# A change to a kernel

A Trainium2 kernel in raw Bass. Each change is traced through the code before it is run; then its result is given, and at the end why.

## The inputs

From the reference program:

~~~python
D_MODEL = 1024
BATCH = 1
SEQ = 128
DEPTH = 1
DEC_BATCH = 1
DEC_SEQ = 512
PAST_LEN = 256
GRID_W = 64
HG_WIDTH = D_MODEL // 2
HG_DK = 128
HG_HEADS = HG_WIDTH // HG_DK
HG_DV = HG_WIDTH // HG_HEADS
HY_WIDTH = D_MODEL - HG_WIDTH
N_IN = 5 * HG_WIDTH + 3 * HY_WIDTH
CHUNK = 64
CONV_W = 3
D_FF = 2816
HY_BANDS = 16
HY_EMB = 1 + 2 * HY_BANDS
HY_ORDER = 64
HY_TARGET = 1e-2
HY_FAST = 0.3
HY_SLOW = 1.5
EPS = 1e-6
kernel_name = "hybrid_hgrn2_hyena_diffusion_step"
F32 = jnp.float32
_drawn_inputs = setup_inputs
def setup_inputs(seed: int = 0) -> dict:
    key = jax.random.key(seed)
    ks = jax.random.split(key, 32)
    n = lambda k, s, sc: jax.random.normal(k, s, F32) * sc
    D = D_MODEL
    return {
        "x_prompt": n(ks[0], (BATCH, SEQ, D), 1.0),
        "x_sample": n(ks[1], (DEC_BATCH, DEC_SEQ, D), 1.0),
        "state_hgrn": n(ks[2], (DEC_BATCH, DEPTH, 2, HG_HEADS, HG_DK, HG_DV), 0.5),
        "c": n(ks[3], (DEC_BATCH, D), 1.0),
        "c_ctx": n(ks[4], (D,), 1.0),
        "w_in": n(ks[5], (DEPTH, D, N_IN), D ** -0.5),
        "w_out": n(ks[6], (DEPTH, D, D), D ** -0.5),
        "ada_w": n(ks[7], (DEPTH, D, 6 * D), 0.5 * D ** -0.5),
        "ada_b": n(ks[8], (DEPTH, 6 * D), 0.02),
        "norm1_w": 1.0 + n(ks[9], (DEPTH, D), 0.05),
        "norm2_w": 1.0 + n(ks[10], (DEPTH, D), 0.05),
        "hg_lb_fwd": n(ks[11], (DEPTH, HG_WIDTH), 1.0),
        "hg_lb_bwd": n(ks[12], (DEPTH, HG_WIDTH), 1.0),
        "hg_norm_w": 1.0 + n(ks[13], (DEPTH, HG_WIDTH), 0.05),
        "hy_conv_w": n(ks[14], (DEPTH, CONV_W, 3 * HY_WIDTH), 0.6),
        "hy_w1": n(ks[15], (DEPTH, HY_EMB, HY_ORDER), HY_EMB ** -0.5),
        "hy_b1": n(ks[16], (DEPTH, HY_ORDER), 0.1),
        "hy_freq1": 1.0 + n(ks[17], (DEPTH, HY_ORDER), 0.05),
        "hy_w2": n(ks[18], (DEPTH, HY_ORDER, HY_ORDER), HY_ORDER ** -0.5),
        "hy_b2": n(ks[19], (DEPTH, HY_ORDER), 0.1),
        "hy_freq2": 1.0 + n(ks[20], (DEPTH, HY_ORDER), 0.05),
        "hy_w3": n(ks[21], (DEPTH, HY_ORDER, 2 * HY_WIDTH), HY_ORDER ** -0.5),
        "hy_d": n(ks[22], (DEPTH, HY_WIDTH), 1.0),
        "hy_norm_w": 1.0 + n(ks[23], (DEPTH, HY_WIDTH), 0.05),
        "ffn_w_up": n(ks[24], (DEPTH, D, 2 * D_FF), D ** -0.5),
        "ffn_conv_w": n(ks[25], (DEPTH, CONV_W, 2 * D_FF), 0.6),
        "ffn_w_down": n(ks[26], (DEPTH, D_FF, D), D_FF ** -0.5),
        "final_norm_w": 1.0 + n(ks[27], (D,), 0.05),
    }
def setup_inputs(seed=0):
    import zlib
    import numpy as np
    out = dict(_drawn_inputs(seed))
    spreads = {}
    factors = {'state_hgrn': 8.0,
     'norm2_w': 4.025,
     'hg_norm_w': 8.0,
     'hy_b1': 8.0,
     'hy_freq1': 8.0,
     'hy_b2': 7.586,
     'hy_freq2': 8.0,
     'hy_norm_w': 5.827}
    for name, (base, spread) in spreads.items():
        noise = np.random.default_rng([zlib.crc32(name.encode()), seed]).standard_normal(out[name].shape)
        drawn = base * np.exp(spread * noise) if base else spread * noise
        out[name] = __import__('jax').numpy.asarray(drawn.astype(out[name].dtype))
    for name, factor in factors.items():
        out[name] = (out[name] * factor).astype(out[name].dtype)
    return out
~~~

## The kernel

This version passes the check below. Parts that the changes do not touch are left out, as marked.

~~~python
import math
from contextlib import ExitStack
import numpy as np
import concourse.bass as bass
from concourse import mybir
F32 = mybir.dt.float32
F32R = mybir.dt.float32r
U32 = mybir.dt.uint32
U8 = mybir.dt.uint8
ALU = mybir.AluOpType
ACT = mybir.ActivationFunctionType
AX = mybir.AxisListType
P = 128
D = 1024
KD = D // P
TS, TP = 512, 128
T = TS + TP
NT = T // P
# ... lines 19 to 25 left out
HEADS = 4
HW = 512
NC = HW // P
# ... lines 29 to 32 left out
LEVELS = 7
EPS = 1e-6
SCALE = P ** -0.5
# ... lines 36 to 40 left out
SPLITS = 4
# ... lines 42 to 44 left out
for _name, _n in (("c", KD), ("c_ctx", KD), ("norm1", KD), ("norm2", KD), ("ada_b", 6 * KD),
                  ("lb_f", NC), ("lb_b", NC), ("hg_norm", NC), ("hy_d", NC), ("hy_norm", NC),
                  ("hy_conv", 3 * 3 * NC), ("ffn_conv", 3 * 2 * NF),
                  ("b1", 1), ("fr1", 1), ("b2", 1), ("fr2", 1)):
    VEC[_name] = _at
# ... lines 50 to 61 stand in the diff
    if kind == "hy":
        return 5 * HW + (i % 3) * HW + (i // 3) * P
    return {"q": 0, "ff": 1, "fb": 2, "g": 4}[kind] * HW + i * P
FINE = (8, 9)
ADA_BLOCKS = (0, 1, 2, 3, 4, 5, 6, 7, 10, 11)
MIXED = 4 * len(FINE)
ADA1, IV, PROJ, ADA2, WOUT, ADA3 = 8, 4, MIXED - 4 + (len(TILES) - MIXED + 4) // 2, 8, 4, 4
SLOT_IV = ADA1
SLOT_PROJ = SLOT_IV + IV
# ... lines 71 to 77 left out
for _f0, _nf in ROUNDS:
    _counts = [RAW] * _nf + 2 * [min(4, _nf - f) // 2 for f in range(0, _nf, 4)]
    for _n in _counts:
# ... lines 81 to 87 stand in the diff
WOUT_UNITS = [(half, n, p) for half in range(2) for n in range(2) for p in range(2)]
def ffn_halves(r):
# ... lines 90 to 100 stand in the diff
        half, n2, p = WOUT_UNITS[n - UNIT_WOUT]
        return SLOT_WOUT + 2 * n2 + half, p
    return FFN_UNITS[n - UNIT_FFN]
ADA_ORDER = (0, 1, 2, 3, 4, 5, 8, 9, 6, 7, 10, 11)
ADA_EARLY = 4
PIECES = 4
def ada_source(e, q):
    b = ADA_ORDER[e]
    if b in FINE:
# ... lines 110 to 117 stand in the diff
LEAD = 3
# ... lines 119 to 127 stand in the diff
                out += [("ada", e, 2 * j), ("ada", e, 2 * j + 1)]
    return out + [("weight", n) for n in range(UNIT_WOUT + LEAD, NU)]
STREAM = stream()
PLACE = {item: r for r, item in enumerate(STREAM)}
assert len(PLACE) == len(STREAM) == NU + PIECES * len(ADA_ORDER)
def unit_last():
    out, plain, down = [], 0, 0
    def token_major(pairs, name, value):
        nonlocal plain
        for _ in range(pairs - 1):
# ... lines 138 to 145 stand in the diff
    for r, (_, nf) in enumerate(ROUNDS):
        order = ffn_halves(r)
        out.extend(("half_made", made + order.index((u, 1)) + 1) for u in range(2 * nf))
        made += len(order)
        for _ in range(2):
            down += NT
            token_major(nf // 2, "down_made", down)
# ... lines 153 to 155 left out
def constants():
# ... lines 157 to 159 left out
    c["masks"] = np.stack([((i >> (l + 1)) == (j >> (l + 1))) & ((i >> l) != (j >> l))
# ... lines 161 to 189 left out
def ap(t, offset, dims):
    base = t[:]
    return bass.AP(tensor=base.tensor, offset=offset, ap=[base.ap[0], *[list(d) for d in dims]])
def build(nc, io):
# ... lines 194 to 197 left out
    def sem(name):
        if name not in sems:
            sems[name] = ctx.enter_context(nc.semaphore(name))
        return sems[name]
    with ctx:
# ... lines 203 to 205 left out
        h_hi = sb(ctx, "h_hi", [KD, T], F32R)
        h_lo = sb(ctx, "h_lo", [KD, T], F32R)
# ... lines 208 to 247 left out
        vtok = sb(heads_v, "vtok", [NT, HW])
# ... lines 249 to 251 left out
        ut = sb(turned, "ut", [NT, HW])
# ... lines 253 to 258 left out
        masks = sb(hg, "masks", [LEVELS, P], U8)
        KK = sb(hg, "KK", [2, T])
        kc = sb(hg, "kc", [2, T])
        qs = sb(hg, "qs", [T])
# ... lines 263 to 265 left out
        kdiag = kc[:, 1, :]
        scores = sb(hg, "scores", [T])
# ... lines 268 to 274 left out
        hy = ExitStack()
        tab = sb(hy, "tab", [2 * 2 * 2 * 2 * P])
        ptab = sb(hy, "ptab", [2, 2, TP])
        U = sb(hy, "U", [2, 2, 2, HW])
        Up = sb(hy, "Up", [2, HW])
# ... lines 280 to 284 left out
        grow1 = sb(hy, "grow1", [2, D])
        hy.close()
# ... lines 287 to 301 left out
        ps = ctx.enter_context(nc.psum_tensor("ps", [P, 8, 512], F32))
# ... lines 303 to 305 left out
        def banks(b, n=T, off=0):
            return ap(ps, b * 512 + off, [(1, n)])
        def linker(eng, own):
            count = {}
            def link(ins, name=None):
                name = name or own
                count[name] = count.get(name, 0) + 1
                ins.then_inc(sem(name), 1)
                eng.wait_ge(sem(name), count[name])
# ... lines 315 to 319 left out
        def unit_free(eng, n):
            name, value = UNIT_LAST[n]
# ... lines 322 to 330 stand in the diff
        def ada_buffer(e):
            if e >= ADA_EARLY:
# ... lines 333 to 347 stand in the diff
        def y_parts(i):
            return (slice(0, 1), slice(1, 2)) if i == NT - 1 else (slice(0, 2),)
# ... lines 350 to 353 left out
        def _(eng):
# ... lines 355 to 382 left out
            load(ptab_k[:, :, :], io["ptab"][:, 0], "ld_ktab")
# ... lines 384 to 390 left out
            eng.wait_ge(sem("state_stored"), 16 * HEADS)
        @block.gpsimd
        def _(eng):
# ... lines 394 to 398 left out
            def gate_out(which):
                eng.wait_ge(sem("mod_ready"), ADA_ORDER.index(5 + 6 * which) + 1)
# ... lines 401 to 404 left out
            eng.wait_ge(sem("h_split"), KD)
# ... lines 406 to 412 left out
            eng.wait_ge(sem("head_steps"), (HEADS - 1) * STEPS + KTURN + 1)
            eng.wait_ge(sem("scores_taken"), HEADS * 8)
            load(tab[:, :].rearrange("p (a b c d) -> p a b c d", a=2, b=2, c=2), io["utab"], "ld_tab")
            store_state(HEADS - 1)
            eng.wait_ge(sem("head_steps"), HEADS * STEPS)
            load(ptab[:, :, :, :], io["ptab"][:, 1:3], "ld_ptab")
            eng.wait_ge(sem("udft"), 4)
# ... lines 420 to 429 left out
        def _(eng):
            link = linker(eng, "act_own")
            A = nc.scalar.activation
            def split_hi(n):
                if n >= NU:
                    return
                src = arrived(eng, ("weight", n))
                if n >= SPLITS:
                    unit_free(eng, n - SPLITS)
                A(w_hi[:, n % SPLITS, :], src, ACT.Copy).then_inc(sem("hi_ready"), 1)
            def spread(src, pad, half, name):
                if half == 0:
                    A(pad[:, 1:1 + 5 * PADROW].rearrange("p (r c) -> p r c", c=PADROW)[:, :, 0:GRID],
                      src.rearrange("p (r c) -> p r c", c=GRID), ACT.Copy).then_inc(sem(name), 1)
                else:
                    A(pad[:, 1 + 5 * PADROW:1 + PADS].rearrange("p (r c) -> p r c", c=PADROW)[:, :, 0:GRID],
                      src[:, 0:3 * GRID].rearrange("p (r c) -> p r c", c=GRID), ACT.Copy)
                    A(pad[:, 1 + PADS:1 + CONV], src[:, 3 * GRID:HT], ACT.Copy).then_inc(sem(name), 1)
            def ada_row(e):
                eng.wait_ge(sem("ada_used"), 2 * e + 2)
                behind = 1 if e >= ADA_EARLY else 2
                if e >= behind:
                    eng.wait_ge(sem("ada_cols"), e + 1 - behind)
                A(ada_buffer(e), ps[:, ADA_BANK[e], :], ACT.Copy).then_inc(sem("ada_row"), 1)
# ... lines 454 to 469 left out
            A(silu_c[:, :, 1], v("c_ctx", 0, KD), ACT.Silu).then_inc(sem("silu_c"), 1)
# ... lines 471 to 497 left out
            split_hi(0)
            split_hi(1)
            eng.wait_ge(sem("gain_ready"), 1)
            def take_odd(n):
                cs = n % 2
# ... lines 503 to 505 left out
                A(part[:, cs, :], ps[:, 4 + 2 * cs + 1, :], ACT.Copy).then_inc(sem("kodd"), 1)
            for k in range(KD):
                modulate(k)
                if k == 4:
# ... lines 510 to 521 stand in the diff
                    if j:
                        eng.wait_ge(sem("head_steps"), h * STEPS + j)
                    A(kc[:, j % 2, :], ap(KK, 0, [(2 << j, T >> (j + 1)), (T + (1 << j), 2), (1, 1 << j)]),
                      ACT.Copy).then_inc(sem("kc_ready"), 1)
                if j == KTURN:
                    eng.wait_ge(sem("head_steps"), h * STEPS + KTURN + 1)
                    eng.wait_ge(sem("ada_cols"), ADA_EARLY + 2 * h + 2)
                    A(ktok[:, :, :, :], banks(4, 2 * 512), ACT.Copy).then_inc(sem("ktok_ready"), 1)
                if j == OUT:
                    eng.wait_ge(sem("head_steps"), h * STEPS + OUT + 1)
                    A(o_hg[:, h, :], banks(6), ACT.Square).then_inc(sem("osq_ready"), 1)
                if j == NORM:
                    eng.wait_ge(sem("head_steps"), h * STEPS + NORM + 1)
                    A(o_hg[:, h, :], banks(4), ACT.Sqrt, scale=1.0 / P, bias=eps[:, :]).then_inc(sem("rms_ready"), 1)
# ... lines 536 to 542 stand in the diff
                src = ps[:, half_bank(n), 0:HT]
                for unit in ahead(n):
                    split_hi(unit)
                if n in ADA_TURN:
                    ada_row(ADA_TURN[n])
                eng.wait_ge(sem("half_made"), n + 1)
                if kind == "q":
                    if i:
                        eng.wait_ge(sem("head_steps"), (i - 1) * STEPS + DIAG + 1)
                    A(qs[:, c0:c0 + HT], src, ACT.Silu).then_inc(sem("half_free"), 1)
                elif kind == "g":
                    if i:
                        eng.wait_ge(sem("heads_done"), i)
                    A(gs[:, c0:c0 + HT], src, ACT.Silu).then_inc(sem("half_free"), 1)
                elif kind in ("ff", "fb"):
                    d = int(kind == "ff")
                    if i:
                        eng.wait_ge(sem("scores_taken"), (i - 1) * 8 + 8)
                        eng.wait_ge(sem("head_steps"), (i - 1) * STEPS + KTURN + 1)
                    A(TT[0][:, d * T + c0:d * T + c0 + HT], src, ACT.Sigmoid)
                    A(KK[:, 1 - d, c0:c0 + HT], src, ACT.Sigmoid, scale=-1.0).then_inc(sem("half_free"), 1)
                else:
                    at = HY_TILES.index(i)
                    if at < 2:
                        eng.wait_ge(sem("pad_zero"), 1)
                    else:
                        eng.wait_ge(sem("hy_conv"), at - 1)
# ... lines 570 to 578 stand in the diff
                for cs in range(2):
                    n = 2 * m + cs
                    eng.wait_ge(sem("udft"), n + 1)
                    if m:
                        eng.wait_ge(sem("uspec_ready"), n - 1)
                    A(prod[:, cs, 0, :], ps[:, UDFT_BANKS[m][2 * cs + 1], :], ACT.Copy).then_inc(sem("uodd"), 1)
# ... lines 585 to 591 stand in the diff
                    A(x1[:, n, i, :], ps[:, HG_BANKS[(n * NT + i) % 2], :], ACT.Copy).then_inc(sem("raw_taken"), 1)
                for k in range(2):
                    split_hi(UNIT_WOUT + 4 + 2 * n + k)
            for c in range(NC):
# ... lines 596 to 598 left out
                A(ap(zc, 0, [(1, 2), (GRID, ROWS), (2, GRID // 2)]),
                  ps[:, Z_BANKS[c % 2][0], :].rearrange("p (e r c) -> p e r c", e=2, r=ROWS), ACT.Copy,
                  scale=knorm[:, 1, c:c + 1]).then_inc(sem("z_taken"), 1)
                eng.wait_ge(sem("zp_made"), c + 1)
                A(zc[:, TS:T], ps[:, Z_BANKS[c % 2][1], 0:TP], ACT.Copy,
# ... lines 604 to 610 left out
            A(rhy[:, 1, :], rhy[:, 0, :], ACT.Sqrt, scale=1.0 / HW, bias=eps[:, :]).then_inc(sem("rms_ready"), 1)
# ... lines 612 to 614 left out
            def scale_tile(i):
# ... lines 616 to 618 left out
                A(xn[:, i % 2, :].rearrange("p (n c) -> p n c", c=HW), x1[:, :, i, :], ACT.Copy,
                  scale=stat[:, 1, 1, i:i + 1]).then_inc(sem("xn_ready"), 1)
            def modulate_tile(i):
                s = int(i == NT - 1)
                if i >= 2:
                    eng.wait_ge(sem("h_split"), KD + i - 1)
                for k in range(KD // 2 if i in SHARED else KD):
                    if k % 4 == 0:
                        eng.wait_ge(sem("x_turned"), 2 * i + k // 4 + 1)
                    last = A(hf2[:, i % 2, k * P:(k + 1) * P], ps[:, TURN_BANKS[i] + k // 4, k % 4 * P:(k % 4 + 1) * P],
                             ACT.Identity, scale=gain[:, 1, k, s:s + 1], bias=mod[:, 3 * KD + k, s:s + 1])
                last.then_inc(sem("h_full"), 1)
            def take_half(n, t, gv, half):
                eng.wait_ge(sem("half_made"), n + 1)
# ... lines 633 to 658 left out
            for r, (f0, nf) in enumerate(ROUNDS):
                for u, half in ffn_halves(r):
# ... lines 661 to 668 left out
                    elif half:
# ... lines 670 to 672 left out
                        A(a_hi[:, f, :], actf[:, :], ACT.Copy).then_inc(sem("ahi_ready"), 1)
# ... lines 674 to 690 left out
        def _(eng):
            link = linker(eng, "dve_own")
            V = nc.vector
            def split_lo(n):
                if n >= NU:
                    return
                r = PLACE["weight", n]
                eng.wait_ge(sem("hi_ready"), n + 1)
                if n >= SPLITS:
                    unit_free(eng, n - SPLITS)
                V.tensor_tensor(w_lo[:, n % SPLITS, :], raw[:, r % RING, :],
                                w_hi[:, n % SPLITS, :].bitcast(F32), ALU.subtract).then_inc(sem("lo_ready"), 1)
# ... lines 703 to 707 left out
            def split_tile(i):
                buf, cols = hf2[:, i % 2, :].rearrange("p (k t) -> p k t", t=P), slice(i * P, (i + 1) * P)
                eng.wait_ge(sem("h_full"), KD + i + 1)
# ... lines 711 to 745 left out
            def sum_groups(e):
                b = ADA_ORDER[e]
                cols = mod[:, 4 * b:4 * b + 4, :]
                eng.wait_ge(sem("ada_cols"), e + 1)
# ... lines 750 to 791 left out
            def join(n):
                m, cs = 1 - n // 2, n % 2
                eng.wait_ge(sem("kodd"), n + 1)
                even = ps[:, 4 + 2 * cs, :]
                link(V.tensor_tensor(kspec[:, m, 0, cs, :], even, part[:, cs, :], ALU.add))
                first, second = (even, part[:, 0, :]) if cs == 0 else (part[:, 1, :], even)
                link(V.tensor_tensor(kspec[:, m, 1, cs, :], first, second, ALU.subtract), "kspec_ready")
            for k in range(KD):
# ... lines 800 to 802 left out
            for n in range(1, 4):
                if n == 3:
                    eng.wait_ge(sem("kdft"), 4)
                    link(V.tensor_copy(kspec_p[:, :, :], ps[:, 0:2, :]), "kspec_ready")
# ... lines 807 to 813 stand in the diff
                fb = NC * d + h
                link(V.tensor_scalar(t0, t0, bound[:, 4, fb:fb + 1], bound[:, 3, fb:fb + 1], ALU.mult, ALU.add))
                link(V.tensor_scalar(KK[:, d, :], KK[:, d, :], bound[:, 4, fb:fb + 1], None, ALU.mult),
                     "k_next" if d else None)
            def start_head(h):
                link(V.tensor_tensor(kdiag, KK[:, 0, :], KK[:, 1, :], ALU.add))
                if h:
                    eng.wait_ge(sem("head_steps"), (h - 1) * STEPS + OUT + 1)
                link(V.scalar_tensor_tensor(out=QQ[:, :, :], in0=ap(qs, 0, [(0, 2), (1, T)]), scalar=SCALE,
                                            in1=ap(TT[0], 0, [(T, 2), (1, T)]), op0=ALU.mult, op1=ALU.mult), "qk_next")
            def pass_k(h, j):
                if not LEVEL0 <= j < KTURN:
                    return
                l = j - LEVEL0
                s, t = 1 << l, TT[l % 2]
                nb, n = T // (2 * s), T // s
                both = ap(KK, 0, [(2 * s, nb), (T + s, 2), (1, s)])
                eng.wait_ge(sem("kc_ready"), LEVELS * h + l + 1)
                link(V.tensor_tensor(both, both, ap(t, n + 1, [(2, nb), (-n - 1, 2), (0, s)]), ALU.mult), "k_next")
# ... lines 833 to 839 stand in the diff
                s = 1 << l
                nb, n = T // (2 * s), T // s
                t, t2 = TT[l % 2], TT[(l + 1) % 2]
                both = [(2 * s, nb), (T + s, 2), (1, s)]
                eng.wait_ge(sem("head_steps"), h * STEPS + j + 1)
# ... lines 845 to 851 stand in the diff
                for d in range(2):
                    for n in range(3):
                        c = n if d == 0 else 3 - n
                        at = (0, 1, 2)[n] if d == 0 else 2 - n
                        idx = c if d == 0 else c - 1
                        prev = state0[:, d, h, :] if n == 0 else states[:, d, at - 1 if d == 0 else at + 1, :]
                        col = (NT + c) if d == 0 else c
                        link(V.scalar_tensor_tensor(out=states[:, d, at, :], in0=prev, scalar=t7[:, col:col + 1],
# ... lines 860 to 863 left out
            def finish_head(h):
                eng.wait_ge(sem("rms_ready"), h + 1)
                link(V.reciprocal(o_hg[:, h, :], o_hg[:, h, :]))
                link(V.scalar_tensor_tensor(out=o_hg[:, h, :], in0=banks(6), scalar=v("hg_norm", h),
                                            in1=o_hg[:, h, :], op0=ALU.mult, op1=ALU.mult))
                link(V.tensor_tensor(o_hg[:, h, :], o_hg[:, h, :], gs[:, :], ALU.mult), "heads_done")
            def step(h, j):
                if j < KTURN:
                    take_level(h, j)
                elif j == KV:
# ... lines 874 to 880 stand in the diff
            link(V.memset(ap(padm, PAD - 1, [(PAD, 2), (1, 1)]), 0.0), "pad_zero")
            for n in range(NH):
                kind, i = TILES[n // 2]
                if step_at(n):
                    pass_k(*step_at(n))
                for unit in ahead(n):
                    split_lo(unit)
# ... lines 888 to 892 left out
                if n % 2 and kind in ("ff", "fb"):
                    eng.wait_ge(sem("half_free"), n + 1)
                    bound_gates(i, int(kind == "fb"))
                if step_at(n):
# ... lines 897 to 902 stand in the diff
                    taps = [v("hy_conv", (w * 3 + what) * NC + c) for w in range(3)]
                    out = cv[:, :] if what == 1 else x2[:, c, :]
                    conv(padm[:, HY_TILES.index(i) % 2, :], out, taps, "hy_conv")
# ... lines 906 to 908 left out
            eng.wait_ge(sem("state_stored"), 16 * HEADS)
            def join_u(m):
                for cs in range(2):
                    eng.wait_ge(sem("uodd"), 2 * m + cs + 1)
                    even, odd = ps[:, UDFT_BANKS[m][2 * cs], :], prod[:, cs, 0, :]
                    link(V.tensor_tensor(U[:, m, 0, cs, :], even, odd, ALU.add))
                    link(V.tensor_tensor(U[:, m, 1, 1 - cs, :], even, odd, ALU.subtract), "uspec_ready")
# ... lines 916 to 930 left out
            eng.wait_ge(sem("half_made"), NH)
            link(V.tensor_copy(h_hi[:, 0:NC, :], o_hg[:, :, :]))
            link(V.tensor_tensor(h_lo[:, 0:NC, :], o_hg[:, :, :], h_hi[:, 0:NC, :].bitcast(F32), ALU.subtract), "heads_split")
            join_u(1)
            split_lo(UNIT_WOUT + LEAD)
            multiply(0)
            multiply(1)
            eng.wait_ge(sem("up_ready"), 1)
# ... lines 939 to 948 left out
            def split_y(c):
                at = (NC + c) * T
# ... lines 951 to 971 left out
            eng.wait_ge(sem("rms_ready"), HEADS + 1)
# ... lines 973 to 989 left out
            eng.wait_ge(sem("raw_taken"), 2 * NT)
# ... lines 991 to 1035 left out
            for r, (f0, nf) in enumerate(ROUNDS):
                for u, half in ffn_halves(r):
# ... lines 1038 to 1042 left out
                    eng.wait_ge(sem("half_free"), n_half)
# ... lines 1044 to 1072 left out
        def _(eng):
            mm = nc.tensor.matmul
            def split_product(out, lhs, rhs, first, last):
                mm(out, lhs[0], rhs[0], start=first, stop=False)
                mm(out, lhs[0], rhs[1], start=False, stop=False)
                return mm(out, lhs[1], rhs[0], start=False, stop=last)
            def unit_ready(n):
                eng.wait_ge(sem("hi_ready"), n + 1)
                eng.wait_ge(sem("lo_ready"), n + 1)
                return w_hi[:, n % SPLITS, :], w_lo[:, n % SPLITS, :]
            def ada_quad(e, j):
# ... lines 1084 to 1086 left out
                elif j == 0 and bank in ADA_BANK[:e]:
                    eng.wait_ge(sem("ada_row"), e - ADA_BANK[:e][::-1].index(bank))
# ... lines 1089 to 1093 left out
            def ada_turn(e):
# ... lines 1095 to 1100 left out
                last.then_inc(sem("ada_cols"), 1)
# ... lines 1102 to 1110 left out
            mm(ps[0:NHID, 1, 0:TP], w1[0:NEMB, :], feats[0:NEMB, TS:T], start=True, stop=True).then_inc(sem("hid_made"), 1)
# ... lines 1112 to 1116 left out
            mm(ps[0:NHID, 1, 0:TP], w2[0:NHID, :], hid[0:NHID, 0, TS:T], start=True, stop=True).then_inc(sem("hid_made"), 1)
# ... lines 1118 to 1169 left out
            for n in range(2, 4):
# ... lines 1171 to 1174 left out
                if n == 2:
                    eng.wait_ge(sem("h_full"), KD)
                    mm(ps[:, 0, :], ptab_k[:, 0, :], filt[:, 0, NT - 1, :], start=True, stop=True)
                    mm(ps[:, 1, :], ptab_k[:, 1, :], decay[:, NT - 1, :], start=True, stop=True).then_inc(sem("kdft"), 1)
            def token_major(unit0, pairs, lhs, name, before, bank=range(NT), part=None, tiles_first=False):
                steps = [(p, i) for p in part or range(pairs) for i in range(NT)]
                if tiles_first:
                    steps.sort(key=lambda step: (step[1] // 2, step[1] < 2 and step[0] == pairs - 1, step[1]))
                for p, i in steps:
                    unit = unit0 + p
                    if i == 0:
                        unit_ready(unit)
                    hi, lo = (w[:, unit % SPLITS, :] for w in (w_hi, w_lo))
                    for kk in range(2):
                        k = 2 * p + kk
                        before(p, i, k)
                        last = split_product(ps[:, bank[i], :], [x[:, k, i * P:(i + 1) * P] for x in lhs],
                                             [x[:, kk * HW:(kk + 1) * HW] for x in (hi, lo)],
                                             k == 0, k == 2 * pairs - 1)
                    if p == pairs - 1:
                        last.then_inc(sem(name), 1)
                    elif i == NT - 1:
                        last.then_inc(sem("unit_done"), 1)
            def before_v(p, i, k):
                if i == 0:
# ... lines 1200 to 1208 stand in the diff
                    eng.wait_ge(sem("qk_next"), 8 * h + 1)
# ... lines 1210 to 1216 stand in the diff
                    eng.wait_ge(sem("kc_ready"), LEVELS * h + l + 1)
# ... lines 1218 to 1227 stand in the diff
                    eng.wait_ge(sem("scores_taken"), 8 * h + 7)
                    for d in range(2):
                        for n, c in enumerate((0, 1, 2, 4) if d == 0 else (1, 2, 3, 4)):
                            last = nc.tensor.transpose(ps[:, 4 + d, n * P:(n + 1) * P], KK[:, d, c * P:(c + 1) * P], ident[:, :])
                elif j == KV:
                    eng.wait_ge(sem("ktok_ready"), h + 1)
                    for d in range(2):
                        for n, c in enumerate((0, 1, 2, 4) if d == 0 else (1, 2, 3, 4)):
                            last = mm(ps[:, 4 + d, n * P:(n + 1) * P], ktok[:, d, n, :], vtok[:, c, h * P:(h + 1) * P],
                                      start=True, stop=True)
                elif j == OUT:
                    eng.wait_ge(sem("new_states"), h + 1)
                    eng.wait_ge(sem("scores_taken"), 8 * h + 8)
                    for c in range(NT):
                        out = ps[:, 6, c * P:(c + 1) * P] if c < 4 else ps[:, 7, 0:P]
                        cols = slice(c * P, (c + 1) * P)
                        last = mm(out, vtok[:, c, h * P:(h + 1) * P], scores[:, cols], start=True, stop=(c == 4))
                        if c < 4:
                            sf = state0[:, 0, h, :] if c == 0 else states[:, 0, c - 1, :]
                            sbk = state0[:, 1, h, :] if c == 3 else states[:, 1, c, :]
                            mm(out, sf, QQ[:, 1, cols], start=False, stop=False)
                            last = mm(out, sbk, QQ[:, 0, cols], start=False, stop=True)
                elif j == NORM:
                    eng.wait_ge(sem("osq_ready"), h + 1)
                    mm(ps[:, 4, :], ones[:, :], o_hg[:, h, 0:TS], start=True, stop=True)
                    last = mm(ps[:, 5, 0:TP], ones[:, :], o_hg[:, h, TS:T], start=True, stop=True)
                last.then_inc(sem("head_steps"), 1)
            def half_product(n, unit, half):
                bank = half_bank(n)
                hi, lo = unit_ready(unit)
                for k in range(KD):
                    cols = slice(half * HT, (half + 1) * HT)
                    last = split_product(ps[:, bank, 0:HT], [x[:, k * P:(k + 1) * P] for x in (hi, lo)],
                                         (h_hi[:, k, cols], h_lo[:, k, cols]), k == 0, k == KD - 1)
                last.then_inc(sem("half_made"), 1)
            def turn_u(i):
                for c in range(NC):
                    if i < 4:
                        e, k = divmod(i, 2)
                        src = ap(u_hy, c * T + 2 * P * k + e, [(2, P)])
                    else:
# ... lines 1269 to 1328 stand in the diff
                        last = split_product(ps[:, HG_BANKS[at % 2], :], [x[:, k, i * P:(i + 1) * P] for x in (h_hi, h_lo)],
                                             [w[:, k % 2 * HW:(k % 2 + 1) * HW] for w in units[k // 2]], k == 0, k == NC - 1)
                    last.then_inc(sem("hg_mixed"), 1)
            def sum_channels(c):
                eng.wait_ge(sem("ysq_ready"), c + 1)
                for i in range(NT):
                    last = mm(ps[:, SUMS, c * NT + i:c * NT + i + 1], sq[:, i * P:(i + 1) * P], ones[:, 0:1],
# ... lines 1336 to 1339 left out
            def z_sample(c):
# ... lines 1341 to 1343 left out
                for e in range(2):
                    for n, (m, cs) in enumerate(((0, 0), (0, 1), (1, 0), (1, 1))):
                        lhs = U[:, m, cs, 0, cols] if e == 0 else U[:, m, 1 - cs, 1, cols]
                        last = mm(ps[:, Z_BANKS[c % 2][0], e * 256:(e + 1) * 256], lhs,
                                  ap(tab, ((m * 2 + cs) * 2 + e) * 2 * P, [(1, 2 * P)]), start=(n == 0), stop=(n == 3))
                last.then_inc(sem("z_made"), 1)
# ... lines 1350 to 1369 stand in the diff
            z_prompt(3)
            units = [unit_ready(UNIT_WOUT + 4 + p) for p in range(4)]
            def mix(i, ns=(0, 1)):
                order = [(n, k) for n in ns for k in range(NC, KD)]
                if i == 0:
                    order.sort(key=lambda step: step[1])
                for n, k in order:
                    if i == 0 and n == 0:
                        if k == KD - 1:
                            sum_channels(2)
                        eng.wait_ge(sem("y_split"), k - NC + 1)
                    last = split_product(ps[:, MIX_BANKS[i] + n, :], [x[:, k, i * P:(i + 1) * P] for x in (h_hi, h_lo)],
                                         [w[:, k % 2 * HW:(k % 2 + 1) * HW] for w in units[2 * n + (k - NC) // 2]],
                                         k == NC, k == KD - 1)
                    if i == NT - 1 and k == KD - 1:
                        last.then_inc(sem("wout_used"), 1)
                    elif k == KD - 1 and n == 1:
# ... lines 1387 to 1389 left out
            def turn_tile(i):
                eng.wait_ge(sem("xn_ready"), i + 1)
                for k in range(KD):
# ... lines 1393 to 1401 left out
            eng.wait_ge(sem("h_full"), KD + 1)
# ... lines 1403 to 1407 left out
            def before_half(n):
                at = n - NH
                if at >= 3:
                    eng.wait_ge(sem("half_free"), n - 2)
                if at == 0:
                    eng.wait_ge(sem("h_split"), KD + 3)
# ... lines 1414 to 1419 left out
                if at == 4:
                    eng.wait_ge(sem("h_split"), KD + NT)
# ... lines 1422 to 1442 left out
def lay_out(x):
# ... lines 1444 to 1461 left out
    def slot(*parts):
        nonlocal s
        at = 0
# ... lines 1465 to 1510 left out
~~~

## The check

Each version is built for the chip and then run in the instruction-level simulator with its race detector on. The run must end, and the outputs must be finite and agree with the reference within bounds. A version can fail by a data race, a semaphore race, a deadlock, NaN or inf, wrong values, a read of memory that it has not written, or a refusal by the build. The simulator fills memory that was never written with NaN and refuses most reads of bytes that still belong to an earlier tile.

## Change 1, to the kernel above

~~~diff
--- before.py
+++ after.py
@@ -50,12 +50,15 @@
     _at += _n
 NVEC = _at
 HY_TILES = [3 * _c + _what for _c in range(NC) for _what in (0, 1)] + [3 * _c + 2 for _c in range(NC)]
+_at_hy = iter(HY_TILES)
 TILES = []
 for _g in range(HEADS):
-    TILES += [("q", _g), ("ff", _g), ("fb", _g), ("hy", HY_TILES[2 * _g]), ("hy", HY_TILES[2 * _g + 1]), ("g", _g)]
-TILES += [("hy", _i) for _i in HY_TILES[2 * HEADS:]]
+    TILES += [("q", _g), ("ff", _g), ("fb", _g)] + [("hy", next(_at_hy)) for _ in range(2 if _g else 0)] + [("g", _g)]
+TILES += [("hy", _i) for _i in _at_hy]
 STEPS = 12
-FIRST_STEP = 7
+FIRST_STEP = 3
+HEAD_TILES = 3
+HEAD_STEPS = 2 * HEAD_TILES - FIRST_STEP
 DIAG, LEVEL0, KTURN, KV, OUT, NORM = 0, 1, 8, 9, 10, 11
 def tile_column(tile):
     kind, i = tile
@@ -81,7 +84,6 @@
         FFN_UNITS += [(_s, _u) for _u in range(_n)]
         _s += 1
 NSLOT = _s
-UNIT_TILE = IV
 UNIT_WOUT = IV + len(TILES)
 UNIT_FFN = UNIT_WOUT + 2 * WOUT
 NU = UNIT_FFN + len(FFN_UNITS)
@@ -90,11 +92,14 @@
     units = range(2 * ROUNDS[r][1])
     first = 4 if r == 0 else 0
     return [(u, half) for half in range(2) for u in units[:first]] + [(u, half) for u in units[first:] for half in range(2)]
+def tile_unit(t):
+    return IV // 2 + t if t < HEAD_TILES else IV + t
+IV_UNITS = (0, 1, HEAD_TILES + 2, HEAD_TILES + 3)
 def weight_source(n):
-    if n < IV:
-        return SLOT_IV + n, 0
+    if n in IV_UNITS:
+        return SLOT_IV + IV_UNITS.index(n), 0
     if n < UNIT_WOUT:
-        t = n - UNIT_TILE
+        t = n - (IV // 2 if n < HEAD_TILES + 2 else IV)
         at = t - (MIXED - IV)
         return (SLOT_IV + IV + t, 0) if at < 0 else (SLOT_IV + MIXED + at // 2, at % 2)
     if n < UNIT_FFN:
@@ -110,8 +115,8 @@
         return SLOT_IV + PIECES * FINE.index(b) + q, 1
     return ADA_SLOTS[2 * ADA_BLOCKS.index(b) + q // 2], q % 2
 def ada_half(e):
-    i = e - ADA_EARLY
-    return 5 + 12 * (i // 2) + 5 * (i % 2)
+    i = e - ADA_EARLY + 1
+    return 1 + 12 * (i // 2) + 5 * (i % 2)
 ADA_QUAD = {ada_half(e) + j: (e, j) for e in range(ADA_EARLY, len(ADA_ORDER)) for j in range(2)}
 ADA_TURN = {ada_half(e) + 2: e for e in range(ADA_EARLY, len(ADA_ORDER))}
 ADA_SUM = {ada_half(e) + 3: e for e in range(ADA_EARLY, len(ADA_ORDER))}
@@ -119,9 +124,9 @@
 LEAD_FFN = 4
 def stream():
     out = [("ada", e, q) for e in range(ADA_EARLY) for q in range(PIECES)]
-    out += [("weight", n) for n in range(UNIT_TILE + LEAD)]
-    for t in range(len(TILES)):
-        out.append(("weight", UNIT_TILE + t + LEAD))
+    out += [("weight", n) for n in range(IV + HEAD_TILES + LEAD)]
+    for t in range(HEAD_TILES, len(TILES)):
+        out.append(("weight", IV + t + LEAD))
         for n in (2 * t, 2 * t + 1):
             if n in ADA_QUAD:
                 e, j = ADA_QUAD[n]
@@ -138,8 +143,9 @@
             plain += 1
             out.append(("unit_done", plain))
         out.append((name, value))
-    token_major(IV, "v_bank", NT)
-    out.extend(("half_made", 2 * t + 2) for t in range(len(TILES)))
+    halves = [("half_made", 2 * t + 2) for t in range(len(TILES))]
+    out += [("unit_done", 1), ("unit_done", 2), *halves[:HEAD_TILES], ("unit_done", 3), ("v_bank", NT), *halves[HEAD_TILES:]]
+    plain = IV - 1
     out.extend(("hg_mixed", NT * (n + 1)) for _, n, _ in WOUT_UNITS[:4])
     out.extend(("wout_used", n + 1) for _, n, _ in WOUT_UNITS[4:])
     made = 2 * len(TILES)
@@ -322,9 +328,12 @@
             eng.wait_ge(sem(name), value)
         NH = 2 * len(TILES)
         def half_bank(n):
-            return n % 3 if n < NH else 5 + (n - NH) % 3
+            if n < 2 * HEAD_TILES:
+                return 5 + n % 3
+            return (2, 0, 1)[n % 3] if n < NH else 5 + (n - NH) % 3
         def step_at(n):
             return divmod(n - FIRST_STEP, STEPS) if FIRST_STEP <= n < FIRST_STEP + HEADS * STEPS else None
+        FIRST_AT = ((2, 3), (3, 1), (3, 4))
         ADA_BANK = (2, 2, 0, 1) + (3,) * (len(ADA_ORDER) - ADA_EARLY)
         TURN_BANK = 3
         V_BANKS = (2, 3, 0, 1, 4)
@@ -333,15 +342,19 @@
                 return ap(ktok, 0, [(1, HW)])
             return row_e[:, :] if e % 2 == 0 else feats[:, 0:HW]
         def ahead(n):
-            return (UNIT_TILE + n // 2 + LEAD,) if n % 2 == 0 else ()
+            if n < 2 * HEAD_TILES:
+                return {0: (4, 5), 2: (6,), 4: (7,)}.get(n, ())
+            return (IV + n // 2 + LEAD,) if n % 2 == 0 else ()
         def sizes(i):
             return ap((part, arg)[i % 2], 0, [(HW, 2), (1, HW)])
-        def score_bank(j):
-            return 6 if j and j % 2 else 4
-        U_BANKS = (3, 2, 0, 1, 4)
-        UDFT_BANKS = ((3, 2, 0, 1), (4, 5, 6, 7))
-        HG_BANKS = (2, 3)
-        Z_BANKS, SUMS = ((4, 5), (6, 3)), 7
+        def score_bank(h, j):
+            return 6 if j and j % 2 or h == 0 and j < HEAD_STEPS else 4
+        U_BANKS = (4, 5, 6, 7, 3)
+        FIRST_TURN = FIRST_STEP + HEADS * STEPS
+        UDFT_BANKS = ((4, 5, 6, 7), (1, 2, 3, 0))
+        UDFT_PROMPT = 4
+        HG_BANKS = (6, 7)
+        Z_BANKS, SUMS = ((4, 5), (2, 3)), 7
         MIX_BANKS = (0, 2, 4, 6, 0)
         TURN_BANKS = (0, 2, 4, 2, 0)
         SHARED = (1, 2, 4)
@@ -510,12 +523,9 @@
                     take_odd(0)
             for n in range(1, 4):
                 take_odd(n)
-            for n in range(2, UNIT_TILE + LEAD):
+            for n in range(2, SPLITS):
                 split_hi(n)
             eng.wait_ge(sem("kspec_ready"), 5)
-            for i in range(NT):
-                eng.wait_ge(sem("v_bank"), i + 1)
-                A(vtok[:, i, :], ps[:, V_BANKS[i], :], ACT.Copy).then_inc(sem("v_ready"), 1)
             def step(h, j):
                 if j < KTURN - 1:
                     eng.wait_ge(sem("k_next"), 8 * h + j + 1)
@@ -536,7 +546,20 @@
             def take_u(i):
                 eng.wait_ge(sem("u_turned"), i + 1)
                 A(ut[:, i, :], ps[:, U_BANKS[i], :], ACT.Copy).then_inc(sem("ut_ready"), 1)
+            def first_steps():
+                split_hi(8)
+                for j in range(HEAD_STEPS):
+                    step(0, j)
+                    if j == 1:
+                        split_hi(9)
+                for i in range(NT):
+                    eng.wait_ge(sem("v_bank"), i + 1)
+                    A(vtok[:, i, :], ps[:, V_BANKS[i], :], ACT.Copy).then_inc(sem("v_ready"), 1)
             for n in range(NH):
+                if n == 2 * HEAD_TILES:
+                    first_steps()
+                if n > FIRST_TURN:
+                    take_u(n - FIRST_TURN - 1)
                 kind, i = TILES[n // 2]
                 half = n % 2
                 c0 = half * HT
@@ -570,9 +593,6 @@
                     spread(src, padm[:, at % 2, :], half, "half_free")
                 if step_at(n):
                     step(*step_at(n))
-                if n >= NH - 2:
-                    for i in (0, 1) if n == NH - 2 else (2, 3):
-                        take_u(i)
             take_u(4)
             eng.wait_ge(sem("state_stored"), 16 * HEADS)
             for m in range(2):
@@ -585,7 +605,7 @@
                 if m == 0:
                     split_hi(UNIT_WOUT + LEAD)
             eng.wait_ge(sem("udft"), 5)
-            A(Up[:, :, :], banks(0, 2 * 512), ACT.Copy).then_inc(sem("up_ready"), 1)
+            A(Up[:, :, :], banks(UDFT_PROMPT, 2 * 512), ACT.Copy).then_inc(sem("up_ready"), 1)
             for n in range(2):
                 for i in range(NT):
                     eng.wait_ge(sem("hg_mixed"), n * NT + i + 1)
@@ -807,7 +827,7 @@
                 join(n)
                 if n < 3:
                     split_lo(n - 1)
-            for n in range(2, UNIT_TILE + LEAD):
+            for n in range(2, SPLITS):
                 split_lo(n)
             def bound_gates(h, d):
                 t0 = TT[0][:, (1 - d) * T:(2 - d) * T]
@@ -833,7 +853,7 @@
             def take_level(h, j):
                 if j == DIAG:
                     eng.wait_ge(sem("head_steps"), h * STEPS + j + 1)
-                    link(V.scalar_tensor_tensor(out=scores[:, :], in0=banks(score_bank(j)), scalar=SCALE,
+                    link(V.scalar_tensor_tensor(out=scores[:, :], in0=banks(score_bank(h, j)), scalar=SCALE,
                                                 in1=ap(ident, 0, [(0, NT), (1, P)]), op0=ALU.mult, op1=ALU.mult), "scores_taken")
                     return
                 l = j - LEVEL0
@@ -845,7 +865,7 @@
                 link(V.tensor_tensor(ap(QQ, 0, both), ap(QQ, 0, both), ap(t, 1, [(2, nb), (n - 1, 2), (0, s)]), ALU.mult), "qk_next")
                 link(V.tensor_tensor(ap(t2, 0, [(nb, 2), (1, nb)]), ap(t, 0, [(n, 2), (2, nb)]),
                                      ap(t, 1, [(n, 2), (2, nb)]), ALU.mult))
-                link(V.copy_predicated(scores[:, :], ap(masks, l * P, [(0, NT), (1, P)]), banks(score_bank(j))), "scores_taken")
+                link(V.copy_predicated(scores[:, :], ap(masks, l * P, [(0, NT), (1, P)]), banks(score_bank(h, j))), "scores_taken")
             def make_states(h):
                 eng.wait_ge(sem("head_steps"), h * STEPS + KV + 1)
                 t7 = TT[LEVELS % 2]
@@ -874,7 +894,6 @@
                     make_states(h)
                 elif j == NORM:
                     finish_head(h)
-            eng.wait_ge(sem("v_bank"), NT)
             eng.wait_ge(sem("ld_hg"), 32)
             link(V.tensor_copy(masks[:, :, :], ap(QQ, 0, [(P, LEVELS), (1, P)]).bitcast(U32)))
             link(V.memset(ap(padm, 0, [(PAD, 2), (PADROW, ROWS + 1)]), 0.0))
@@ -897,6 +916,13 @@
                     step(*step_at(n))
                 if n % 2 and kind == "fb":
                     start_head(i)
+                if n == 2 * HEAD_TILES - 1:
+                    split_lo(8)
+                    for j in range(HEAD_STEPS):
+                        pass_k(0, j)
+                        step(0, j)
+                        if j == 1:
+                            split_lo(9)
                 if n % 2 and kind == "hy":
                     eng.wait_ge(sem("half_free"), n + 1)
                     c, what = divmod(i, 3)
@@ -1200,9 +1226,22 @@
                     eng.wait_ge(sem("h_split"), k + 1)
                 if p == 0 and i == 2 and k == 0:
                     eng.wait_ge(sem("kspec_ready"), 5)
-            token_major(0, IV, (h_hi, h_lo), "v_bank", before_v, V_BANKS)
-            def chunk(j, c):
-                b = score_bank(j)
+            def value_units(ps0, after):
+                for p in ps0:
+                    hi, lo = unit_ready(IV_UNITS[p])
+                    for i in range(NT):
+                        for kk in range(2):
+                            k = 2 * p + kk
+                            before_v(p, i, k)
+                            last = split_product(ps[:, V_BANKS[i], :], [x[:, k, i * P:(i + 1) * P] for x in (h_hi, h_lo)],
+                                                 [x[:, kk * HW:(kk + 1) * HW] for x in (hi, lo)], k == 0, k == KD - 1)
+                        if p == IV - 1:
+                            last.then_inc(sem("v_bank"), 1)
+                        elif i == NT - 1:
+                            last.then_inc(sem("unit_done"), 1)
+                        after(p, i)
+            def chunk(h, j, c):
+                b = score_bank(h, j)
                 return ps[:, b, c * P:(c + 1) * P] if c < 4 else ps[:, b + 1, 0:P]
             def step(h, j):
                 if j == DIAG:
@@ -1210,7 +1249,7 @@
                     if h:
                         eng.wait_ge(sem("rms_ready"), h)
                     for c in range(NT):
-                        last = mm(chunk(j, c), kdiag[:, c * P:(c + 1) * P], qs[:, c * P:(c + 1) * P], start=True, stop=True)
+                        last = mm(chunk(h, j, c), kdiag[:, c * P:(c + 1) * P], qs[:, c * P:(c + 1) * P], start=True, stop=True)
                 elif j < KTURN:
                     l = j - LEVEL0
                     s = 1 << l
@@ -1218,10 +1257,12 @@
                     eng.wait_ge(sem("qk_next"), 8 * h + 1 + l)
                     if j == 1 and h:
                         eng.wait_ge(sem("heads_done"), h)
-                    if j >= 2:
+                    if h == 0 and j <= HEAD_STEPS:
+                        eng.wait_ge(sem("scores_taken"), j)
+                    elif j >= 2:
                         eng.wait_ge(sem("scores_taken"), 8 * h + j - 1)
                     for c in range(NT):
-                        last = mm(chunk(j, c), kc[:, l % 2, c * P:(c + 1) * P],
+                        last = mm(chunk(h, j, c), kc[:, l % 2, c * P:(c + 1) * P],
                                   ap(QQ, c * P, [(2 * s, P // (2 * s)), (T + s, 2), (1, s)]), start=True, stop=True)
                 elif j == KTURN:
                     eng.wait_ge(sem("k_next"), 8 * h + 8)
@@ -1269,60 +1310,62 @@
                         src = u_hy[:, c, TS:T]
                     last = nc.tensor.transpose(ps[:, U_BANKS[i], c * P:(c + 1) * P], src, ident[:, :])
                 last.then_inc(sem("u_turned"), 1)
+            def first_steps(p, i):
+                if (p, i) in FIRST_AT:
+                    step(0, FIRST_AT.index((p, i)))
+            value_units((0, 1), lambda p, i: None)
             for n in range(NH):
-                if n < 3:
-                    eng.wait_ge(sem("v_ready"), V_BANKS.index(n) + 1)
-                else:
+                if n == 2 * HEAD_TILES:
+                    value_units((2, 3), first_steps)
+                if 2 * HEAD_TILES <= n < 2 * HEAD_TILES + 3:
+                    eng.wait_ge(sem("v_ready"), V_BANKS.index(half_bank(n)) + 1)
+                elif n >= 3:
                     eng.wait_ge(sem("half_free"), n - 2)
-                if n == 3:
+                half_product(n, tile_unit(n // 2), n % 2)
+                if n == 2 * HEAD_TILES:
+                    eng.wait_ge(sem("v_ready"), V_BANKS.index(3) + 1)
+                if n == 2 * HEAD_TILES + 1:
                     eng.wait_ge(sem("v_ready"), NT)
-                half_product(n, UNIT_TILE + n // 2, n % 2)
                 if n in ADA_QUAD:
                     ada_quad(*ADA_QUAD[n])
                 if n in ADA_TURN:
                     ada_turn(ADA_TURN[n])
-                if step_at(n):
+                if n >= 2 * HEAD_TILES and step_at(n):
                     step(*step_at(n))
-                if n == NH - 2:
+                if n == FIRST_TURN:
                     eng.wait_ge(sem("u_ready"), NC)
+                    eng.wait_ge(sem("rms_ready"), HEADS)
+                if n == FIRST_TURN + 2:
+                    eng.wait_ge(sem("heads_done"), HEADS)
+                if n == FIRST_TURN + 4:
                     eng.wait_ge(sem("ada_taken"), len(ADA_ORDER))
-                    turn_u(0)
-                    eng.wait_ge(sem("half_free"), NH - 2)
-                    turn_u(1)
-            eng.wait_ge(sem("half_free"), NH - 1)
-            turn_u(2)
-            eng.wait_ge(sem("half_free"), NH)
-            turn_u(3)
+                if n >= FIRST_TURN:
+                    turn_u(n - FIRST_TURN)
             eng.wait_ge(sem("ld_tab"), 16)
+            eng.wait_ge(sem("ut_ready"), 4)
             for m in range(2):
                 if m:
-                    eng.wait_ge(sem("heads_done"), HEADS)
+                    eng.wait_ge(sem("half_free"), NH)
                     eng.wait_ge(sem("ut_ready"), NT)
                 for cs in range(2):
-                    if (m, cs) == (0, 1):
-                        eng.wait_ge(sem("rms_ready"), HEADS)
-                        turn_u(4)
                     for e in range(2):
-                        if (m, cs) == (0, 0):
-                            eng.wait_ge(sem("ut_ready"), 2 * e + 2)
-                        elif m == 0:
-                            eng.wait_ge(sem("ut_ready"), 4)
                         for k in range(2):
                             table = ap(tab, ((cs * 2 + e) * 2 + k) * 2 * P + m * P, [(1, P)])
                             last = mm(ps[:, UDFT_BANKS[m][2 * cs + e], :], table, ut[:, 2 * e + k, :],
                                       start=(k == 0), stop=(k == 1))
                     last.then_inc(sem("udft"), 1)
-            eng.wait_ge(sem("uspec_ready"), 2)
+            eng.wait_ge(sem("uspec_ready"), 1)
             eng.wait_ge(sem("ld_ptab"), 16)
-            mm(ps[:, 0, :], ptab[:, 0, 0, :], ut[:, NT - 1, :], start=True, stop=True)
-            mm(ps[:, 1, :], ptab[:, 0, 1, :], ut[:, NT - 1, :], start=True, stop=True).then_inc(sem("udft"), 1)
+            for cs in range(2):
+                last = mm(ps[:, UDFT_PROMPT + cs, :], ptab[:, 0, cs, :], ut[:, NT - 1, :], start=True, stop=True)
+            last.then_inc(sem("udft"), 1)
             eng.wait_ge(sem("heads_split"), 1)
             for n in range(2):
                 units = [unit_ready(UNIT_WOUT + 2 * n + p) for p in range(2)]
                 for i in range(NT):
                     at = n * NT + i
-                    if at == 1:
-                        eng.wait_ge(sem("uspec_ready"), 1)
+                    if at == 0:
+                        eng.wait_ge(sem("uspec_ready"), 2)
                     if at >= 2:
                         eng.wait_ge(sem("raw_taken"), at - 1)
                     for k in range(NC):
@@ -1350,20 +1393,20 @@
             def z_prompt(c):
                 if c == 0:
                     eng.wait_ge(sem("zspec_ready"), 3)
-                if c == 1:
-                    eng.wait_ge(sem("raw_taken"), 2 * NT)
                 if c >= 2:
                     eng.wait_ge(sem("z_ready"), c - 1)
                 for cs in range(2):
                     last = mm(ps[:, Z_BANKS[c % 2][1], 0:TP], Up[:, cs, c * P:(c + 1) * P], ptab[:, 1, cs, :],
                               start=(cs == 0), stop=(cs == 1))
                 last.then_inc(sem("zp_made"), 1)
+            eng.wait_ge(sem("up_ready"), 1)
             z_sample(0)
             z_sample(1)
             z_prompt(0)
             z_sample(2)
             z_prompt(1)
             z_sample(3)
+            eng.wait_ge(sem("raw_taken"), 2 * NT)
             sum_channels(0)
             z_prompt(2)
             sum_channels(1)
~~~

### Trace

1. The hunks in order.
- TILES: head 0 loses its two "hy" tiles. FIRST_STEP goes from 7 to 3. HEAD_TILES=3, HEAD_STEPS=3. `step_at` is untouched.
- Units: UNIT_TILE is removed, and `tile_unit` and IV_UNITS=(0,1,5,6) are added, with `weight_source` following.
- `ada_half`, `stream()` and `unit_last()` are reordered to match.
- Banks: `half_bank` (5..7, then 2,0,1), `ahead`, `score_bank(h, j)`, U_BANKS, UDFT_BANKS, UDFT_PROMPT, HG_BANKS and Z_BANKS.
- - Scalar queue: the early vtok copies move into a new `first_steps()` called at n==6; `take_u` moves to the top of the loop body; Up is read from bank 4.
- Vector queue: the `v_bank` wait is dropped; after n==5 comes a block that runs `pass_k`/`step` for j=0..2.
- Tensor queue: `value_units` is split in two around n==6, steps 0..2 of head 0 sit inside it, the waits for halves and `turn_u` change, and so do the `udft`, hg and z orders.

2. Tile and unit counts. HY_TILES has 12 entries. TILES = 4 + 3*6 + 6 = 28, so NH=56 as before. Units 0,1 are values, 2,3,4 are tiles 0..2, 5,6 are values, and `tile_unit(3)`=7. `weight_source(5)` gives SLOT_IV+2; `weight_source(2)` has t=0 and `weight_source(7)` has t=3. The numbering is consistent.

3. Does the assert on STREAM hold? The first range covers weights 0..9, t=3..27 appends IV+t+3 = 10..34, and the tail starts at UNIT_WOUT+LEAD = 35. `ada_half(4)` = 1+0+5 = 6, e=5 gives 13, and e=11 gives 49. All quads fall at n>=6, inside the loop over t>=3. Nothing is doubled or missing.

4. `unit_last` against the issue order: `unit_done` 1, 2, halves 2, 4, 6, `unit_done` 3, `v_bank` 5, then halves 8 onward. The tensor queue issues value units 0 and 1 (`unit_done` 1, 2), halves 0..5, then value unit 5 (`unit_done` 3) and value unit 6 (`v_bank`). With `plain = IV - 1` = 3 the later count continues correctly.

5. Early PSUM use. `value_units((0,1))` writes banks 2,3,0,1,4, and at p=0, i=2 `before_v` waits for `kspec_ready` 5, which covers the joins' reads of banks 4 and 6, those of banks 5 and 7 by `take_odd`, and the copy of banks 0,1. Half 0 goes to bank 5 after that wait. Half 3 returns to bank 5 behind `half_free` >= 1. No overlap appears in these trips.

6. Next, the step schedule. `step_at(n)` is `divmod(n - FIRST_STEP, STEPS) if FIRST_STEP <= n < ...`. With FIRST_STEP=3: n=3 gives (0,0), n=4 gives (0,1), n=5 gives (0,2), n=6 gives (0,3). The tensor queue guards its call with `if n >= 2 * HEAD_TILES and step_at(n)`. Do the other two queues exclude n=3..5?

7. Scalar loop: the unchanged lines are `if step_at(n):` / `step(*step_at(n))`, with no bound on n. A tuple (0,0) is non-empty, hence true. So at n=3 the queue runs step(0,0), beyond the copies in `first_steps()`. Vector loop: `if step_at(n): pass_k(*step_at(n))` and `if step_at(n):` / `step(*step_at(n))` are also unguarded, beyond the new block after n=5. The steps 0..2 would be issued twice on both queues, and first too early.

8. Vector queue at n=3. Tile 1 is ("ff", 0). Before it, `ahead(0)` split units 4 and 5 and `ahead(2)` split 6, whose predecessor unit 2 is released by `half_made` 2. `pass_k(0,0)` returns because 0 < LEVEL0. `bound_gates(0, 0)` runs after `half_free` >= 4, which the scalar queue supplies at its half 3. Then `step(0,0)` enters `take_level`, DIAG: `eng.wait_ge(sem("head_steps"), h * STEPS + j + 1)` means `head_steps` >= 1.

9. Who raises `head_steps` to 1? Only the tensor queue's `step`, whose first call is `step(0, FIRST_AT.index((p, i)))` at (2,3), inside `value_units((2, 3), ...)` at n==6. Can that queue reach it? Halves 3, 4, 5 wait `half_free` 1, 2, 3, all met once the scalar queue has taken half 2. Units 3 and 4 are split. Unit 5 needs `hi_ready` and `lo_ready` >= 6, met by `ahead(0)`. So p=2, i=0..3 are issued and step(0,0) begins with `eng.wait_ge(sem("qk_next"), 8 * h + 1)`, i.e. `qk_next` >= 1.

10. Who raises `qk_next` to 1? `start_head(0)`, under `if n % 2 and kind == "fb"`, first true at n=5 on the vector queue. That queue stands at n=3. Its wait precedes `start_head` in its own program, so the tensor queue waits on vector n=5 and vector n=3 waits on tensor step(0,0). The cycle is closed with two members.

11. The scalar queue, at n=3, has posted `half_free` 4 and then runs step(0,0), whose j=0 wait is `k_next` >= 1. The value comes from `bound_gates(0, 1)` (`"k_next" if d`), also at vector n=5. It stalls as a third member. Could an unseen line change this? The left-out vector lines before `bound_gates` lie before the printed, unguarded call, and `step_at` itself is printed whole. `start_head` is defined once and its loop call is printed.

12. Contrast with FIRST_STEP=7: step(0,0) came at n=7, after `start_head(0)` at n=5, so the unguarded calls were harmless. Here the value 3 places them two trips before it.

13. Remaining places, briefly. U_BANKS places u tile 0 in bank 4 at n=51, after `rms_ready` 4, which follows the norm sums. Bank 6 at n=53 follows `heads_done` 4, and bank 3 at n=55 follows `ada_taken`. UDFT for m=1 uses banks 1,2,3,0 after `half_free` NH and `ut_ready` 5. The prompt transform in banks 4,5 follows `uspec_ready` 1, and `link` on the preceding join orders its reads. The second `uspec_ready` precedes hg in bank 6. Z in bank 4 follows `up_ready`. These look ordered, and all lie after the stall.

14. Weighing: the banks and unit numbering trace cleanly, and no race or unwritten read was found before n=3 of the vector loop. The circular wait is independent of timing: vector n=3 on `head_steps`, tensor on `qk_next`, scalar on `k_next`. The forecast is a hang at the first head's diagonal step.

Verdict before the run: it deadlocks (chance of passing: 3 in 100).

### Result

The version deadlocked.

~~~text
DeadlockException: Deadlock detected!
simulate(): machine quiescent with 39 timeline(s) still parked — deadlock:
  core 0 I-125: parked on SemWait { wait: SyncWait { sync_type: semaphore, id: 117, ant_name: Some("hi_ready"), wait_mode: sem_ge_imm, wait_value: Some(8), wait_reg: None }, receive_overhead_ns: 0 }
  core 0 I-2083: parked on SemWait { wait: SyncWait { sync_type: semaphore, id: 128, ant_name: Some("head_steps"), wait_mode: sem_ge_imm, wait_value: Some(1), wait_reg: None }, receive_overhead_ns: 7 }
  core 0 I-4356: parked on SemWait { wait: SyncWait { sync_type: semaphore, id: 203, ant_name: Some("qk_next"), wait_mode: sem_ge_imm, wait_value: Some(1), wait_reg: None }, receive_overhead_ns: 29 }
[cut]
~~~

## Trying a fix

Steps 7 to 11 found it: I-2083 is the vector wait for `head_steps` 1, I-4356 the tensor wait for `qk_next` 1; the scalar line is cut. `step_at` must start at 6, for all queues. Likewise `ktok` at n=11 waits `ada_cols` 6, but `ada_turn(5)` now comes at n=15, after KV.

~~~diff
--- before.py
+++ after.py
@@ -333,5 +333,5 @@
             return (2, 0, 1)[n % 3] if n < NH else 5 + (n - NH) % 3
         def step_at(n):
-            return divmod(n - FIRST_STEP, STEPS) if FIRST_STEP <= n < FIRST_STEP + HEADS * STEPS else None
+            return divmod(n - FIRST_STEP, STEPS) if 2 * HEAD_TILES <= n < FIRST_STEP + HEADS * STEPS else None
         FIRST_AT = ((2, 3), (3, 1), (3, 4))
         ADA_BANK = (2, 2, 0, 1) + (3,) * (len(ADA_ORDER) - ADA_EARLY)
@@ -536,5 +536,5 @@
                 if j == KTURN:
                     eng.wait_ge(sem("head_steps"), h * STEPS + KTURN + 1)
-                    eng.wait_ge(sem("ada_cols"), ADA_EARLY + 2 * h + 2)
+                    eng.wait_ge(sem("ada_cols"), ADA_EARLY + 2 * h + 1)
                     A(ktok[:, :, :, :], banks(4, 2 * 512), ACT.Copy).then_inc(sem("ktok_ready"), 1)
                 if j == OUT:
~~~

Steps 0 to 2 are then issued once per queue, and n=6 continues with step 3. At the four `KTURN` trips, n=11, 23, 35 and 47, the finished `ada_turn` calls number 5, 7, 9 and 11, exactly the new counts, so `ktok` is free and no later turn is awaited. The next row follows the KV reads through `ada_used`. The main risk is memory reuse in left-out lines, especially the earlier writes of `ut`. Chance of passing: 77 in 100.

The patched version passed the check.

The run confirms that the two edits together complete and agree with the reference; it was not run on a chip. It tests neither edit alone, so the `ada_cols` deadlock rests on the count in the code. The patch cures the fault and gives up no part of the change. That the next row follows the KV reads rests on the increment of `ada_used`, which stands in the left-out lines of `ada_quad`. The tensor guard `n >= 2 * HEAD_TILES and` is now redundant and could go. The risk named for `ut` did not show.

## Why change 1 failed

When a queue issues its first steps outside a shared trip map, the map must leave those steps out on that queue; here only the tensor call was bounded, and the other two queues met step (0,0) before the vector queue's own `start_head(0)`, on which it depends. Before the change `FIRST_STEP = 7` put step (0,0) after `start_head(0)` at n=5.

A wait on a count also must not ask for an increment that its producer can reach only after what the wait releases. The change moved head 0's KTURN from n=15 to n=11, but `ada_turn(5)` from n=12 to n=15.

A chip would hang too: the code's semaphore waits cannot be satisfied.

The trace in hindsight. The forecast was right, by the right cause. Steps 6 to 10 decided it: the unguarded calls at n=3, then `head_steps` against `qk_next`. Step 11's `k_next` stall is not in the printed part of the message, but `hi_ready` stuck below 8 fits it. Step 13 is incomplete: it did not count `ada_cols` after `ada_half` and `FIRST_STEP` moved, and so missed the second deadlock at head 0's KTURN. The patched version waits for 5 there. Step 13's bank orders agree with the simulator pass, which settles nothing about a chip.

To carry over. When a constant that maps loop trips to pipeline steps is lowered and some steps are issued elsewhere, evaluate the map for the first trips on every queue that calls it, and recount each wait whose producer's trip moved by a different amount.
